# A change to a kernel

A Trainium2 kernel in raw Bass. Each change is traced through the code before it is run; then its result is given, and at the end why.

## The inputs

From the reference program:

~~~python
D_MODEL = 1024
BATCH = 1
SEQ = 256
DEPTH = 1
HEAD_DIM = 64
N_FOX_HEADS = D_MODEL // 128
N_DIFF_HEADS = D_MODEL // 256
DIFF_V_DIM = 2 * HEAD_DIM
FOX_WIDTH = N_FOX_HEADS * HEAD_DIM
DIFF_QK_WIDTH = N_DIFF_HEADS * 2 * HEAD_DIM
DIFF_WIDTH = N_DIFF_HEADS * DIFF_V_DIM
MIX_WIDTH = FOX_WIDTH + DIFF_WIDTH
FOX_Q0 = 0
FOX_K0 = FOX_Q0 + FOX_WIDTH
FOX_V0 = FOX_K0 + FOX_WIDTH
FOX_F0 = FOX_V0 + FOX_WIDTH
DIFF_Q0 = FOX_F0 + N_FOX_HEADS
DIFF_K0 = DIFF_Q0 + DIFF_QK_WIDTH
DIFF_V0 = DIFF_K0 + DIFF_QK_WIDTH
IN_WIDTH = DIFF_V0 + DIFF_WIDTH
BLOCK_Q = 128
NUM_BUCKETS = 32
MAX_DISTANCE = 128
N_EXPERTS = 32
TOP_K = 4
D_FF = D_MODEL
SWIGLU_ALPHA = 1.702
SWIGLU_LIMIT = 7.0
MOE_BLOCK = 256
PLE_DIM = 256
NORM_EPS = 1e-6
NEG_INF = -1e30
kernel_name = 'hybrid_fox_diffattn_moe_ple'
_drawn_inputs = setup_inputs
def setup_inputs(seed: int = 0) -> dict:
    key = jax.random.key(seed)
    ks = jax.random.split(key, 26)
    f32 = jnp.float32
    nrm = lambda k, shape, s: jax.random.normal(k, shape, f32) * s
    gain = lambda k, shape: 1.0 + 0.02 * jax.random.normal(k, shape, f32)
    return {
        'x': nrm(ks[0], (BATCH, SEQ, D_MODEL), 1.0),
        'p': nrm(ks[1], (DEPTH, BATCH, SEQ, PLE_DIM), 1.0),
        'rel_bias': nrm(ks[2], (NUM_BUCKETS, N_DIFF_HEADS), 0.3),
        'g_attn': gain(ks[3], (DEPTH, D_MODEL)),
        'w_in': nrm(ks[4], (DEPTH, D_MODEL, IN_WIDTH), D_MODEL ** -0.5),
        'b_f': 3.0 + 0.5 * jax.random.normal(ks[5], (DEPTH, N_FOX_HEADS), f32),
        'g_fox_q': gain(ks[6], (DEPTH, HEAD_DIM)),
        'g_fox_k': gain(ks[7], (DEPTH, HEAD_DIM)),
        'g_diff_q': gain(ks[8], (DEPTH, HEAD_DIM)),
        'g_diff_k': gain(ks[9], (DEPTH, HEAD_DIM)),
        'lambda_q1': nrm(ks[10], (DEPTH, HEAD_DIM), 0.1),
        'lambda_k1': nrm(ks[11], (DEPTH, HEAD_DIM), 0.1),
        'lambda_q2': nrm(ks[12], (DEPTH, HEAD_DIM), 0.1),
        'lambda_k2': nrm(ks[13], (DEPTH, HEAD_DIM), 0.1),
        'g_subln': gain(ks[14], (DEPTH, DIFF_V_DIM)),
        'w_out': nrm(ks[15], (DEPTH, MIX_WIDTH, D_MODEL), MIX_WIDTH ** -0.5),
        'g_mlp': gain(ks[16], (DEPTH, D_MODEL)),
        'w_router': nrm(ks[17], (DEPTH, D_MODEL, N_EXPERTS), D_MODEL ** -0.5),
        'b_router': nrm(ks[18], (DEPTH, N_EXPERTS), 0.01),
        'w1': nrm(ks[19], (DEPTH, N_EXPERTS, D_MODEL, 2 * D_FF), D_MODEL ** -0.5),
        'b1': nrm(ks[20], (DEPTH, N_EXPERTS, 2 * D_FF), 0.01),
        'w2': nrm(ks[21], (DEPTH, N_EXPERTS, D_FF, D_MODEL), D_FF ** -0.5),
        'b2': nrm(ks[22], (DEPTH, N_EXPERTS, D_MODEL), 0.01),
        'g_ple': gain(ks[23], (DEPTH, D_MODEL)),
        'w_ple_gate': nrm(ks[24], (DEPTH, D_MODEL, D_MODEL), D_MODEL ** -0.5),
        'w_ple_proj': nrm(ks[25], (DEPTH, PLE_DIM, D_MODEL), PLE_DIM ** -0.5),
    }
def setup_inputs(seed=0):
    import zlib
    import numpy as np
    out = dict(_drawn_inputs(seed))
    spreads = {}
    factors = {'g_fox_q': 5.014,
     'g_fox_k': 5.149,
     'lambda_q1': 6.816,
     'g_subln': 2.746,
     'b1': 8.0,
     'b2': 8.0,
     'g_ple': 200.0,
     'b_router': 2.892}
    for name, (base, spread) in spreads.items():
        noise = np.random.default_rng([zlib.crc32(name.encode()), seed]).standard_normal(out[name].shape)
        drawn = base * np.exp(spread * noise) if base else spread * noise
        out[name] = __import__('jax').numpy.asarray(drawn.astype(out[name].dtype))
    for name, factor in factors.items():
        out[name] = (out[name] * factor).astype(out[name].dtype)
    return out
~~~

## The kernel

This version passes the check below. Parts that the changes do not touch are left out, as marked.

~~~python
import numpy as np
import concourse.bass as bass
from concourse import mybir
from concourse.alu_op_type import AluOpType as ALU
from contextlib import ExitStack
F32 = mybir.dt.float32
I32 = mybir.dt.int32
U32 = mybir.dt.uint32
ACT = mybir.ActivationFunctionType
X = mybir.AxisListType.X
P = 128
T = 256
TT = T // P
D = 1024
KD = D // P
FOX_HEADS, DIFF_HEADS, HD, DV = 8, 4, 64, 128
AUG = HD + 2
FOX_F0 = 3 * FOX_HEADS * HD
GROUP = 512
GROUP_COL = [0, 512, 1024, FOX_F0 + 8, FOX_F0 + 520, FOX_F0 + 1032]
# ... lines 21 to 27 left out
BUCKETS, VROW = 32, 384
E = 32
TOPK = 4
SLOTS = 64
MORE = T // SLOTS - 1
EXTRA = T * TOPK // SLOTS
ITEMS = E + EXTRA
COLS = ITEMS + 2
RING = 12
CH = 2048
ORDER = ([("proj", 0), ("cum", 0)]
         + [s for u in range(1, 5) for s in (("proj", u), ("qkT", u - 1))]
         + [("proj", 5), ("sc", 0), ("sc", 1)]
         + [("proj", 6), ("pt", 0), ("pt", 1), ("sc", 2), ("sc", 3)]
         + [("proj", 7), ("qkT", 6), ("pv", 0), ("pv", 1), ("pt", 2), ("pt", 3), ("sc", 4), ("sc", 5)]
# ... lines 43 to 51 stand in the diff
    return bass.AP(ap.tensor, ap.offset, dims)
class Turns:
    def __init__(self, eng, sem):
        self.eng, self.sem, self.n, self.base = eng, sem, 0, 0
    def step(self, ins):
        ins.then_inc(self.sem, 1)
        self.n += 1
    def link(self, ins):
        self.step(ins)
        self.eng.wait_ge(self.sem, self.base + self.n)
def build(nc, a, out):
    with ExitStack() as ctx:
        def sb(name, shape, dt=F32):
            return ctx.enter_context(nc.sbuf_tensor(name, shape, dt))
        def sem(name):
            return ctx.enter_context(nc.semaphore(name))
        ring = sb("ring", [P, RING, CH])
        wide = sb("wide", [P, KD, D])
        hres = sb("hres", [P, TT, D])
        xn = sb("xn", [P, TT, D])
        aT = sb("aT", [P, KD, T])
        junk = aT[:, :, :].rearrange("p k t -> p (k t)").rearrange("p (h n) -> p h n", h=TT)
        ident = sb("ident", [P, P])
        upper = sb("upper", [P, P])
        ones = sb("ones", [P, P])
# ... lines 77 to 83 stand in the diff
            v = small[:, col[0]:col[0] + n]
            col[0] += n
            return v if len(shape) == 1 else v.rearrange("p (a b) -> p a b", a=shape[0])
        ssq, rstd, mhalf = cut(TT), cut(TT), cut(8)
        gains = cut(6)
        gq66, gk66, gq2, gk2, gsub, one = (gains[:, i:i + 1] for i in range(6))
        bf, z, zn, ze, logf = cut(8), cut(TT, 8), cut(TT, 8), cut(TT, 8), cut(TT, 8)
        cpos, cneg = cut(TT, 8), cut(TT, 8)
# ... lines 92 to 98 stand in the diff
            v = arena[:, off:off + n]
            if len(shape) == 2:
                v = v.rearrange("p (a b) -> p a b", a=shape[0])
            if len(shape) == 3:
                v = v.rearrange("p (a b c) -> p a b c", a=shape[0], b=shape[1])
            return v
        qkn = [at(0, 8, AUG), at(528, 8, AUG)]
        qkn_flat = [at(0, GROUP), at(528, GROUP)]
        fqT, fkT = at(1056, 8, T), at(3104, 8, T)
        vrow = at(1056, DIFF_HEADS, VROW)
        bucket = at(2592, VROW)
        relb = at(2976, DIFF_HEADS)
        lamv = at(2984, 4, HD)
        lamp = at(3240, 2, HD)
        grow = at(3368, P)
        dqT, dkT = at(5152, 4, T), at(6176, 4, T)
        fv, dv = at(7200, TT, GROUP), at(8224, TT, GROUP)
        t5 = at(9248, DIFF_HEADS, T)
        fmask = at(10272, T)
        S = [at(10528, VROW), at(10912, VROW)]
        PT = [at(11296, VROW), at(11680, VROW)]
        sq = at(12064, GROUP)
        b1r, b2r = at(1056, 2 * D), at(3104, D)
# ... lines 122 to 124 left out
        def take(*shape):
            v = at(o[0], *shape)
            o[0] += int(np.prod(shape))
            return v
# ... lines 129 to 131 left out
        outs = take(2, 512)
        Sel, SG, SGT = take(TT, 2 * SLOTS), take(TT, 3 * SLOTS), take(2, T)
        expert1 = take(2 * SLOTS)
# ... lines 135 to 146 stand in the diff
        ints = sb("ints", [1, EXTRA + 1], I32)
        Y = [ctx.enter_context(nc.psum_tensor(f"sum{i}", [P, 512], F32)) for i in range(4)]
        H = ctx.enter_context(nc.psum_tensor("hidden", [P, 1024], F32))
        GB = ctx.enter_context(nc.psum_tensor("tokens", [P, 512], F32))
        TB = ctx.enter_context(nc.psum_tensor("outputs", [P, 512], F32))
        B = Y + [H[:, 0:512], H[:, 512:1024], GB, TB]
        skew = nc.dram_tensor("skew", (P, DIFF_HEADS * VROW), F32, kind="Internal").ap()
        names = """consts_made mhalf_made gain_ones gain_scaled masked_bucket vec_loaded head_loaded wf_loaded router_loaded
            gcols_T gcols_ready vrow_T vrow_ready skew_stored t5_loaded
            sums_ready mean_ready pow_done xn_ready xT_done xT_ready
            f_done z_ready fe_ready logf_ready cum_done c_ready lam_ready lam_exp
# ... lines 158 to 164 stand in the diff
            dve_turn act_turn pool_turn""".split()
        s = {n: sem(n) for n in names}
        x_loaded = [sem(f"x_loaded{i}") for i in range(TT)]
# ... lines 168 to 173 left out
        def unit_free(eng, u):
            if u in QK_UNITS:
                eng.wait_ge(s["qk_scaled"], QK_UNITS.index(u) + 1)
            else:
                eng.wait_ge(s["v_copied"], V_UNITS.index(u) + 1)
        turned_after, n_turned = {}, 0
        for step, i in ORDER:
# ... lines 181 to 183 left out
        for step, i in ORDER:
# ... lines 185 to 236 left out
        def _(pool):
# ... lines 238 to 257 left out
            def power(src, dst):
                nonlocal k
                k += 1
                pool.wait_ge(s["mean_ready"], k)
# ... lines 262 to 302 stand in the diff
                              (gsub, "g_subln")):
                act.dma_start(dst, a[name].rearrange("a p -> p a")).then_inc(s["head_loaded"], 16)
            for i, name in enumerate(("lambda_q1", "lambda_k1", "lambda_q2", "lambda_k2")):
                act.dma_start(lamv[:, i, :], bass.AP(a[name].tensor, a[name].offset,
                                                     [[0, P], [1, HD]])).then_inc(s["head_loaded"], 16)
            act.dma_start(wr[:, :, :], rows(a["w_router"][0])).then_inc(s["router_loaded"], 16)
            act.wait_ge(s["vrow_T"], 1)
# ... lines 310 to 321 stand in the diff
            tn.link(c.activation(ze, zn, ACT.Exp))
            c.activation(ze, ze, ACT.Ln, bias=one).then_inc(s["fe_ready"], 1)
            def tr_copy(j, dst, src, scale):
# ... lines 325 to 331 stand in the diff
                if step == "proj":
# ... lines 333 to 363 left out
                elif step == "pv" and i >= 8:
                    act.wait_ge(s["pv_done"], i + 1)
# ... lines 366 to 372 stand in the diff
                        tr_copy(j, aT[:, 4 * i:4 * i + 4, tt * P:(tt + 1) * P],
# ... lines 374 to 387 stand in the diff
                for i in range(2):
                    act.wait_ge(s["glu_ready"], 2 * p + (i + 1))
                    c.activation(sig, glu, ACT.Sigmoid, scale=ALPHA).then_inc(s["sig_ready"], 1)
                    if i == 0:
                        act.wait_ge(s["sgt_done"], p + 1)
                        c.copy(SGT.rearrange("p a t -> p (a t)"), GB[:, :]).then_inc(s["sgt_taken"], 1)
                    act.wait_ge(s["hT_done"], 2 * p + (i + 1))
                    c.copy(hT.rearrange("p k c -> p (k c)"), TB[:, :]).then_inc(s["hT_taken"], 1)
# ... lines 396 to 404 stand in the diff
        @block.tensor
        def _(pe):
            mm, tr = nc.tensor.matmul, nc.tensor.transpose
            pe.wait_ge(s["consts_made"], 2)
            pe.wait_ge(s["vec_loaded"], 16 * 5)
            tr(B[0][:, 0:3 * KD], grow[0:3 * KD, :], ident[0:3 * KD, 0:3 * KD]).then_inc(s["gcols_T"], 1)
            pe.wait_ge(s["masked_bucket"], 1)
            for h in range(DIFF_HEADS):
# ... lines 413 to 428 stand in the diff
                for k in range(KD):
                    ins = mm(B[6][:, 8 * tt:8 * tt + 8], aT[:, k, tt * P:(tt + 1) * P], wf[:, k, :],
# ... lines 431 to 433 left out
            def bank_turn():
# ... lines 435 to 440 stand in the diff
                    if i == 0:
                        pe.wait_ge(s["gcols_ready"], 1)
# ... lines 443 to 496 left out
                elif step == "pv":
# ... lines 498 to 506 left out
                        pe.wait_ge(s["v_copied"], 2 if i < 8 else 4)
# ... lines 508 to 513 stand in the diff
                        bank = bank_turn()
                        for b in range(4):
                            ins = tr(bank[:, b * P:(b + 1) * P], xn[:, tt, (4 * i + b) * P:(4 * i + b + 1) * P],
# ... lines 517 to 569 stand in the diff
                        ins = mm(GB[:, k * P:(k + 1) * P], xn[:, tt, (4 * b + k) * P:(4 * b + k + 1) * P],
                                 Sel[:, tt, :], start=(k == 0 and tt == 0), stop=(tt == 1), skip_group_check=True)
                ins.then_inc(s["gath_done"], 1)
            def combine():
                for q in range(4):
                    tt, half = q // 2, q % 2
# ... lines 576 to 586 stand in the diff
                for i in range(2):
# ... lines 588 to 650 left out
            for q in range(4):
                tt, half = q // 2, q % 2
                for k in range(2):
# ... lines 654 to 660 stand in the diff
                pe.wait_ge(s["xT_ready"], 8 + max(q + 1, 2 * tt + 2))
# ... lines 662 to 666 left out
        def _(dve):
            v = nc.vector
# ... lines 669 to 677 stand in the diff
                n_pow += 1
# ... lines 679 to 699 stand in the diff
                dve.wait_ge(s["head_loaded"], 16 * 11)
                tn.link(v.tensor_tensor(lamp, lamv[:, 0:4:2, :], lamv[:, 1:4:2, :], ALU.mult))
                v.tensor_reduce(lam[:, 0:2], lamp, X, ALU.add).then_inc(s["lam_ready"], 1)
# ... lines 703 to 709 stand in the diff
            dve.wait_ge(s["f_done"], 1)
# ... lines 711 to 723 left out
            for step, i in ORDER:
# ... lines 725 to 743 left out
                elif step == "sc":
                    w, bank = S[i % 2], B[2 + i % 2]
                    dve.wait_ge(s["sc_done"], i + 1)
                    if 2 <= i < 10:
                        dve.wait_ge(s["turned"], turned_after["pt", i - 2])
                    elif i >= 10:
                        dve.wait_ge(s["turned"], turned_after["pt", i // 2 + 3])
                    if i == 0:
                        dve.wait_ge(s["consts_made"], 3)
                    if i == 8:
                        dve.wait_ge(s["t5_loaded"], 16)
                    bias = fmask if i < 8 else t5[:, (i - 8) // 2, :]
                    v.tensor_tensor(w[:, 0:P], bank[:, 0:P], bias[:, P:T], ALU.add)
                    v.tensor_tensor(w[:, P:VROW], bank[:, P:VROW], bias, ALU.add).then_inc(s["sc_masked"], 1)
# ... lines 758 to 761 left out
                elif step == "pt" and i < 8:
                    dve.wait_ge(s["exp_done"], 2 * i + 2)
                    tn.link(v.reciprocal(rsum[:, i % 2, :], esum[:, i % 2, :]))
# ... lines 765 to 773 stand in the diff
                                           in1=S[0][:, P:VROW], op0=ALU.mult,
                                           op1=ALU.add).then_inc(s["comb_ready"], 1)
                    dve.wait_ge(s["comb_ready"], i - 7)
                elif step == "pv":
                    bank, n = B[6 + i % 2], HD if i < 8 else DV
                    if i < 8:
                        dve.wait_ge(s["pv_done"], i + 1)
                        r, c0 = rsum[:, i % 2, :], i * HD
                    else:
# ... lines 783 to 853 stand in the diff
            def four(t, n):
# ... lines 855 to 862 left out
            def bias_of(i):
                v.tensor_copy(expert1.rearrange("p (i c) -> p i c", i=2),
                              spread(Eall[:, bass.ds(i, 2)], 2, SLOTS)).then_inc(s["expert_ready"], 1)
            def take_tokens(b):
# ... lines 867 to 881 stand in the diff
            with dve.Fori(0, pairs) as p:
# ... lines 883 to 903 left out
            for q in range(4):
                tt, half = q // 2, q % 2
                h = hres[:, tt, half * 512:(half + 1) * 512]
                v.tensor_tensor(h, Y[q][:, :], h, ALU.add).then_inc(s["y_taken"], 1)
            def embedding():
# ... lines 909 to 915 stand in the diff
# ... lines 916 to 925 left out
    table = np.zeros((BUCKETS + 1, VROW), np.float32)
# ... lines 927 to 935 left out
        table[bucket, n] = 1.0
# ... lines 937 to 950 left out
~~~

## The check

Each version is built for the chip and then run in the instruction-level simulator with its race detector on. The run must end, and the outputs must be finite and agree with the reference within bounds. A version can fail by a data race, a semaphore race, a deadlock, NaN or inf, wrong values, a read of memory that it has not written, or a refusal by the build. The simulator fills memory that was never written with NaN and refuses most reads of bytes that still belong to an earlier tile.

## Change 1, to the kernel above

~~~diff
--- before.py
+++ after.py
@@ -43,9 +43,10 @@
          + [("proj", 8), ("qkT", 7), ("pv", 2), ("pv", 3), ("pt", 4), ("pt", 5), ("sc", 6), ("sc", 7)]
          + [("proj", 9), ("qkT", 8), ("pv", 4), ("pv", 5), ("pt", 6), ("pt", 7)]
          + [("proj", 10), ("qkT", 9), ("pv", 6), ("pv", 7), ("sc", 8), ("sc", 9)]
-         + [("proj", 11), ("pt", 8), ("sc", 10), ("sc", 11)]
-         + [("mix", 0), ("pt", 9), ("sc", 12), ("sc", 13), ("pv", 8), ("pt", 10), ("sc", 14), ("sc", 15), ("pv", 9),
-            ("pt", 11), ("pv", 10), ("pv", 11), ("mix", 1)])
+         + [("proj", 11), ("pt", 8), ("sc", 10), ("sc", 11), ("mix", 0), ("out", 0)]
+         + [("pv", 8), ("pt", 9), ("sc", 12), ("sc", 13), ("out", 1)]
+         + [("pv", 9), ("pt", 10), ("sc", 14), ("sc", 15), ("out", 2)]
+         + [("pv", 10), ("pt", 11), ("out", 3), ("pv", 11), ("mix", 1)])
 def spread(ap, axis, n):
     dims = [list(d) for d in ap.ap]
     dims.insert(axis, [0, n])
@@ -77,7 +78,7 @@
         gcols = sb("gcols", [P, 3 * KD])
         wf = sb("wf", [P, KD, FOX_HEADS])
         wr = sb("wr", [P, KD, E])
-        small = sb("small", [P, 224])
+        small = sb("small", [P, 226])
         col = [0]
         def cut(*shape):
             n = int(np.prod(shape))
@@ -92,7 +93,7 @@
         ms, qr = cut(8), cut(8)
         lam, zlow = cut(6), cut(TT, 8)
         nmax, esum, rsum, nl = cut(2, 2), cut(2, 2), cut(2, 2), cut(2)
-        dms, dr = cut(2), cut(2)
+        dms, dr, dr2 = cut(2), cut(2), cut(2)
         arena = sb("arena", [P, 12576])
         def at(off, *shape):
             n = int(np.prod(shape))
@@ -135,12 +136,13 @@
         P1i, Gi = take(TT, COLS), take(TT, COLS)
         iota1, iotae, iota16, iotap = take(SLOTS), take(E), take(EXTRA), take(1)
         lg, mx8, idxf, e4, es = take(TT, E), take(TT, 8), take(TT, 8), take(TT, 4), take(TT)
-        M, G, P1 = take(TT, E), take(TT, E), take(TT, E)
+        M = take(TT, E)
         oh, ohg = at(4128, TT, 4, E), at(4384, TT, 4, E)
         P1T, GT = at(0, T), at(256, T)
         cnt, extra, offs, over = at(512, 1), at(513, 1), at(514, MORE), at(518, MORE)
-        Er, Eall, Bneg = at(522, MORE, EXTRA), at(570, COLS), at(620, COLS)
+        Er, Eall, Bneg = at(522, MORE, EXTRA), at(570, COLS), at(620, EXTRA + 2)
         nv0 = at(670, TT)
+        mid_junk = at(5152, TT, D)
         brow = at(672, E)
         assert o[0] <= 12576, o[0]
         idx8 = sb("idx8", [P, TT, 8], U32)
@@ -158,7 +160,8 @@
             proj_done sq_ready qk_scaled v_copied qk_ready turned turned_copied
             sc_done sc_masked sc_max exp_done comb_ready pt_done pt_copied pv_done pv_taken dsum_ready
             mixT_done mixT_copied wout_loaded out_done res_ready
-            router_pe router_dve router_act tables_ready b_loaded b_used
+            logits_done top_ready mask_ready gate_exp ranks_done extra_ready byexpert_T byexpert_ready offs_done
+            items_ready tables_done tables_ready iotas_made b_loaded b_used
             b1_cleared chunk_used sel_ready sg_ready expert_ready gath_done gath_taken glu_ready sig_ready
             hid_ready hT_done hT_taken out_taken sgt_done sgt_taken comb_done
             gate_loaded tail_loaded y_taken pT_done pT_ready pp_done gate_done sigmoid_ready gated y_final stored
@@ -262,41 +265,48 @@
                 g.tensor_tensor(dst, src, mhalf[:, 0:src.shape[1]], ALU.pow).then_inc(s["pow_done"], 1)
             for pair in pows["norm"]:
                 power(*pair)
-            pool.wait_ge(s["skew_stored"], 16)
             n = DIFF_HEADS * VROW
             back = bass.AP(skew.tensor, skew.offset + P - 1, [[n - 1, P], [VROW, DIFF_HEADS], [1, T]])
-            pool.dma_start(t5, back).then_inc(s["t5_loaded"], 16)
             for step, i in ORDER:
+                if (step, i) == ("proj", 6):
+                    pool.wait_ge(s["skew_stored"], 16)
+                    pool.dma_start(t5, back).then_inc(s["t5_loaded"], 16)
                 if step == "proj" and i in QK_UNITS:
                     power(*pows["qk"][0])
                 if step == "pv" and i >= 8:
                     power(*pows["sub"][0])
-            pool.wait_ge(s["sc_done"], 8)
-            pool.wait_ge(s["pv_done"], 8)
+            pool.wait_ge(s["pv_done"], 12)
+            pool.wait_ge(s["sc_masked"], 16)
+            g.iota(iota1, [[1, SLOTS]], base=1, channel_multiplier=0,
+                   allow_small_or_imprecise_dtypes=True).then_inc(s["iotas_made"], 1)
+            g.iota(iotae, [[1, E]], base=0, channel_multiplier=0,
+                   allow_small_or_imprecise_dtypes=True).then_inc(s["iotas_made"], 1)
+            g.iota(iota16, [[1, EXTRA]], base=0, channel_multiplier=0,
+                   allow_small_or_imprecise_dtypes=True).then_inc(s["iotas_made"], 1)
+            g.iota(iotap, [[0, 1]], base=0, channel_multiplier=1,
+                   allow_small_or_imprecise_dtypes=True).then_inc(s["iotas_made"], 1)
             g.memset(b1r, 0.0).then_inc(s["b1_cleared"], 1)
             for pair in pows["norm"]:
                 power(*pair)
-            g.iota(iota1, [[1, SLOTS]], base=1, channel_multiplier=0,
-                   allow_small_or_imprecise_dtypes=True).then_inc(s["consts_made"], 1)
-            g.iota(iotae, [[1, E]], base=0, channel_multiplier=0,
-                   allow_small_or_imprecise_dtypes=True).then_inc(s["consts_made"], 1)
-            g.iota(iota16, [[1, EXTRA]], base=0, channel_multiplier=0,
-                   allow_small_or_imprecise_dtypes=True).then_inc(s["consts_made"], 1)
-            g.iota(iotap, [[0, 1]], base=0, channel_multiplier=1,
-                   allow_small_or_imprecise_dtypes=True).then_inc(s["consts_made"], 1)
             for pair in pows["norm"]:
                 power(*pair)
         @block.scalar
         def _(act):
             c = nc.scalar
             tn = Turns(act, s["act_turn"])
+            act.dma_start(bucket[0:BUCKETS + 1, :], a["buckets"]).then_inc(s["vec_loaded"], 16)
+            act.dma_start(relb[0:BUCKETS, :], a["rel_bias"]).then_inc(s["vec_loaded"], 16)
             for i, name in enumerate(("g_attn", "g_mlp", "g_ple")):
                 act.dma_start(grow[i * KD:(i + 1) * KD, :],
                               a[name][0].rearrange("(k p) -> k p", p=P)).then_inc(s["vec_loaded"], 16)
-            act.dma_start(relb[0:BUCKETS, :], a["rel_bias"]).then_inc(s["vec_loaded"], 16)
-            act.dma_start(bucket[0:BUCKETS + 1, :], a["buckets"]).then_inc(s["vec_loaded"], 16)
             act.dma_start(wf[:, :, :], rows(w_in[:, FOX_F0:FOX_F0 + 8])).then_inc(s["wf_loaded"], 16)
             act.dma_start(bf, bass.AP(a["b_f"].tensor, a["b_f"].offset, [[0, P], [1, 8]])).then_inc(s["wf_loaded"], 16)
+            def sums(tt, scratch):
+                c.activation(scratch[:, tt, :], hres[:, tt, :], ACT.Square,
+                             accum_out=ssq[:, tt:tt + 1]).then_inc(s["sums_ready"], 1)
+            for tt in range(TT):
+                act.wait_ge(x_loaded[tt], 16)
+                sums(tt, junk)
             act.wait_ge(s["gain_ones"], 1)
             for dst, name in ((gq66[0:HD], "g_fox_q"), (gk66[0:HD], "g_fox_k"), (gq2[0:HD], "g_diff_q"),
                               (gq2[HD:P], "g_diff_q"), (gk2[0:HD], "g_diff_k"), (gk2[HD:P], "g_diff_k"),
@@ -310,12 +320,6 @@
             for h in range(DIFF_HEADS):
                 ins = c.copy(vrow[:, h, :], B[2 + h][:, 0:VROW])
             ins.then_inc(s["vrow_ready"], 1)
-            def sums(first):
-                for tt in range(TT):
-                    first(tt)
-                    c.activation(junk[:, tt, :], hres[:, tt, :], ACT.Square,
-                                 accum_out=ssq[:, tt:tt + 1]).then_inc(s["sums_ready"], 1)
-            sums(lambda tt: act.wait_ge(x_loaded[tt], 16))
             act.wait_ge(s["lam_ready"], 1)
             c.activation(lam[:, 2:4], lam[:, 0:2], ACT.Exp).then_inc(s["lam_exp"], 1)
             act.wait_ge(s["z_ready"], 1)
@@ -325,7 +329,6 @@
                 act.wait_ge(s["turned"], j + 1)
                 c.activation(dst, src, ACT.Copy if isinstance(scale, float) else ACT.Identity,
                              scale=scale).then_inc(s["turned_copied"], 1)
-            act.wait_ge(s["head_loaded"], 16 * 11)
             act.wait_ge(s["gain_scaled"], 1)
             j = 0
             for step, i in ORDER:
@@ -366,7 +369,7 @@
                     act.wait_ge(s["pow_done"], powers_before[step, i])
                     for b in range(TT):
                         ins = c.activation(sq[:, b * DV:(b + 1) * DV], B[6 + i % 2][:, b * DV:(b + 1) * DV],
-                                           ACT.Square, accum_out=dms[:, b:b + 1])
+                                           ACT.Square, scale=rsum[:, 0, b:b + 1], accum_out=dms[:, b:b + 1])
                         ins.then_inc(s["dsum_ready"], 1)
                 elif step == "mix":
                     for tt in range(TT):
@@ -374,14 +377,12 @@
                                 TRB[j % 2][:, :].rearrange("p (h t) -> p h t", h=4), gsub if i else 1.0)
                         j += 1
             act.dma_start(brow[0:1, :], a["b_router"]).then_inc(s["router_loaded"], 16)
-            def after_out(tt):
+            for tt in range(TT):
                 act.wait_ge(s["res_ready"], 2 * tt + 2)
-                act.wait_ge(s["out_done"], 4)
-            sums(after_out)
-            act.wait_ge(s["router_dve"], 1)
-            for tt in range(TT):
+                sums(tt, mid_junk)
+                act.wait_ge(s["top_ready"], tt + 1)
                 c.activation(e4[:, tt, :], mx8[:, tt, 0:TOPK], ACT.Exp, bias=nv0[:, tt:tt + 1],
-                             accum_out=es[:, tt:tt + 1]).then_inc(s["router_act"], 1)
+                             accum_out=es[:, tt:tt + 1]).then_inc(s["gate_exp"], 1)
             act.wait_ge(s["tables_ready"], 1)
             n = act.value_load(ints[0:1, EXTRA:EXTRA + 1], min_val=0, max_val=EXTRA)
             with act.Fori(0, (n + 1) // 2 + E // 2) as p:
@@ -396,9 +397,9 @@
                     act.wait_ge(s["chunk_used"], 2 * RING * p + (i + 1) * RING)
                     c.copy(outs[0:SLOTS, i, :], TB[0:SLOTS, :])
                     c.copy(outs[SLOTS:P, 1 - i, :], TB[SLOTS:P, :]).then_inc(s["out_taken"], 1)
-            def after_moe(tt):
+            for tt in range(TT):
                 act.wait_ge(s["y_taken"], 2 * tt + 2)
-            sums(after_moe)
+                sums(tt, junk)
             for q in range(4):
                 act.wait_ge(s["gate_done"], q + 1)
                 c.activation(ring[:, q, 0:512], Y[q][:, :], ACT.Sigmoid).then_inc(s["sigmoid_ready"], 1)
@@ -413,16 +414,16 @@
                 ins = mm(B[2 + h][:, 0:VROW], spread(relb[0:BUCKETS + 1, h], 1, P), bucket[0:BUCKETS + 1, :],
                          start=True, stop=True)
             ins.then_inc(s["vrow_T"], 1)
-            def turn_x(k, banks, first):
-                for tt in range(TT):
-                    pe.wait_ge(s["xn_ready"], TT * k + tt + 1)
-                    for b in range(2):
-                        first(2 * tt + b)
-                        for j in range(4):
-                            ins = tr(banks[2 * tt + b][:, j * P:(j + 1) * P],
-                                     xn[:, tt, (4 * b + j) * P:(4 * b + j + 1) * P], ident[:, :])
-                        ins.then_inc(s["xT_done"], 1)
-            turn_x(0, B[2:6], lambda q: pe.wait_ge(s["vrow_ready"], 1))
+            def turn_x(k, tt, banks):
+                pe.wait_ge(s["xn_ready"], TT * k + tt + 1)
+                for b in range(2):
+                    for m in range(4):
+                        ins = tr(banks[2 * tt + b][:, m * P:(m + 1) * P],
+                                 xn[:, tt, (4 * b + m) * P:(4 * b + m + 1) * P], ident[:, :])
+                    ins.then_inc(s["xT_done"], 1)
+            pe.wait_ge(s["vrow_ready"], 1)
+            for tt in range(TT):
+                turn_x(0, tt, B[2:6])
             pe.wait_ge(s["wf_loaded"], 32)
             for tt in range(TT):
                 pe.wait_ge(s["xT_ready"], 2 * tt + 2)
@@ -435,6 +436,13 @@
                 if j >= 2:
                     pe.wait_ge(s["turned_copied"], j - 1)
                 return TRB[j % 2]
+            def project(q, part):
+                tt, half = q // 2, q % 2
+                for k in range(4 * part, 4 * part + 4):
+                    ins = mm(B[q][:, :], aT[:, k, tt * P:(tt + 1) * P], wide[:, k, half * 512:(half + 1) * 512],
+                             start=(k == 0), stop=(k == KD - 1))
+                if part:
+                    ins.then_inc(s["out_done"], 1)
             for step, i in ORDER:
                 if step == "proj":
                     g, tt = i // 2, i % 2
@@ -508,6 +516,15 @@
                     mm(bank[:, 0:n], w[:, 0:P], v[0], start=True, stop=True)
                     mm(bank[:, n:2 * n], w[:, P:T], v[0], start=True, stop=False)
                     mm(bank[:, n:2 * n], w[:, T:VROW], v[1], start=False, stop=True).then_inc(s["pv_done"], 1)
+                elif step == "out":
+                    if i == 0:
+                        pe.wait_ge(s["wout_loaded"], 16)
+                        pe.wait_ge(s["turned_copied"], turned_after["mix", 0])
+                    if i < 2:
+                        unit_free(pe, 10 + i)
+                    else:
+                        pe.wait_ge(s["sc_masked"], 13 + i)
+                    project(i, 0)
                 elif step == "mix":
                     pe.wait_ge(s["pv_taken"], 12 if i else 8)
                     for tt in range(TT):
@@ -517,53 +534,29 @@
                                      ident[:, :])
                         ins.then_inc(s["turned"], 1)
                         j += 1
-            pe.wait_ge(s["wout_loaded"], 16)
-            pe.wait_ge(s["turned_copied"], j)
-            for q, bank in enumerate((B[0], B[1], B[2], B[3])):
-                tt, half = q // 2, q % 2
-                for k in range(KD):
-                    ins = mm(bank[:, :], aT[:, k, tt * P:(tt + 1) * P], wide[:, k, half * 512:(half + 1) * 512],
-                             start=(k == 0), stop=(k == KD - 1))
-                ins.then_inc(s["out_done"], 1)
-            turn_x(1, B[4:8], lambda q: None)
-            pe.wait_ge(s["router_loaded"], 32)
-            pe.wait_ge(s["res_ready"], 4)
-            for tt in range(TT):
+            def router(tt):
                 pe.wait_ge(s["xT_ready"], 4 + 2 * tt + 2)
                 for k in range(KD):
-                    mm(B[0][:, tt * E:(tt + 1) * E], aT[:, k, tt * P:(tt + 1) * P], wr[:, k, :],
-                       start=(k == 0), stop=False)
-                ins = mm(B[0][:, tt * E:(tt + 1) * E], ones[0:1, :], brow[0:1, :], start=False, stop=True)
-            ins.then_inc(s["router_pe"], 1)
-            pe.wait_ge(s["router_dve"], 2)
-            mm(B[1][:, 0:E], upper[:, :], M[:, 0, :], start=True, stop=True)
-            mm(B[1][:, E:2 * E], ones[:, :], M[:, 0, :], start=True, stop=False)
-            mm(B[1][:, E:2 * E], upper[:, :], M[:, 1, :], start=False, stop=True)
-            mm(B[1][0:E, 2 * E:2 * E + 1], M[:, 0, :], ones[:, 0:1], start=True, stop=False)
-            mm(B[1][0:E, 2 * E:2 * E + 1], M[:, 1, :], ones[:, 0:1], start=False, stop=True) \
-                .then_inc(s["router_pe"], 1)
-            pe.wait_ge(s["router_dve"], 3)
-            for q, src in enumerate((P1, G)):
-                for tt in range(TT):
-                    ins = tr(B[2][0:E, q * T + tt * P:q * T + (tt + 1) * P], src[:, tt, :], ident[:, :])
-            ins.then_inc(s["router_pe"], 1)
-            mm(B[3][0:E, 0:1], upper[0:E, 0:E], extra[0:E, :], start=True, stop=True)
-            mm(B[3][0:1, 1:2], ones[0:E, 0:1], extra[0:E, :], start=True, stop=True).then_inc(s["router_pe"], 1)
-            pe.wait_ge(s["router_dve"], 4)
-            for tt in range(TT):
-                mm(B[4][:, tt * COLS:(tt + 1) * COLS], P1T[0:E, tt * P:(tt + 1) * P], Eall[0:E, :],
-                   start=True, stop=False)
-                mm(B[4][:, tt * COLS:(tt + 1) * COLS], ones[0:E, :], Bneg[0:E, :], start=False, stop=True)
-                mm(B[4][:, (TT + tt) * COLS:(TT + tt + 1) * COLS], GT[0:E, tt * P:(tt + 1) * P], Eall[0:E, :],
-                   start=True, stop=True)
-            mm(B[5][0:1, 0:EXTRA], iotap[0:E, :], Eall[0:E, E:ITEMS], start=True, stop=True) \
-                .then_inc(s["router_pe"], 1)
-            pe.wait_ge(s["b_loaded"], 32)
-            for q in range(4):
-                tt, half = q // 2, q % 2
-                ins = mm(Y[q][:, :], GT[0:E, tt * P:(tt + 1) * P], b2r[0:E, half * 512:(half + 1) * 512],
-                         start=True, stop=False, skip_group_check=True)
-            ins.then_inc(s["b_used"], 1)
+                    mm(B[tt][:, 0:E], aT[:, k, tt * P:(tt + 1) * P], wr[:, k, :], start=(k == 0), stop=False)
+                mm(B[tt][:, 0:E], ones[0:1, :], brow[0:1, :], start=False, stop=True).then_inc(s["logits_done"], 1)
+            pe.wait_ge(s["turned_copied"], j)
+            project(0, 1)
+            project(1, 1)
+            project(2, 1)
+            turn_x(1, 0, B[4:8])
+            project(3, 1)
+            pe.wait_ge(s["router_loaded"], 32)
+            pe.wait_ge(s["res_ready"], 2)
+            router(0)
+            turn_x(1, 1, B[4:8])
+            router(1)
+            pe.wait_ge(s["mask_ready"], 2)
+            mm(B[2][:, 0:E], upper[:, :], M[:, 0, :], start=True, stop=True)
+            mm(B[2][:, E:2 * E], ones[:, :], M[:, 0, :], start=True, stop=False)
+            mm(B[2][:, E:2 * E], upper[:, :], M[:, 1, :], start=False, stop=True)
+            mm(B[2][0:E, 2 * E:2 * E + 1], M[:, 0, :], ones[:, 0:1], start=True, stop=False)
+            mm(B[2][0:E, 2 * E:2 * E + 1], M[:, 1, :], ones[:, 0:1], start=False, stop=True) \
+                .then_inc(s["ranks_done"], 1)
             def gather(b):
                 for k in range(4):
                     for tt in range(TT):
@@ -576,11 +569,35 @@
                     ins = mm(Y[q][:, :], SGT[:, half, tt * P:(tt + 1) * P], outs[:, half, :],
                              start=False, stop=False, skip_group_check=True)
                 ins.then_inc(s["comb_done"], 1)
-            pe.wait_ge(s["tables_ready"], 1)
             pe.wait_ge(s["sel_ready"], 1)
             gather(0)
+            for q, table in enumerate((P1i, Gi)):
+                for tt in range(TT):
+                    ins = tr(B[4][0:E, q * T + tt * P:q * T + (tt + 1) * P], table[:, tt, 0:E], ident[:, :])
+            ins.then_inc(s["byexpert_T"], 1)
+            pe.wait_ge(s["extra_ready"], 1)
+            mm(B[5][0:E, 0:1], upper[0:E, 0:E], extra[0:E, :], start=True, stop=True)
+            mm(B[5][0:1, 1:2], ones[0:E, 0:1], extra[0:E, :], start=True, stop=True).then_inc(s["offs_done"], 1)
             pe.wait_ge(s["gath_taken"], 1)
             gather(1)
+            pe.wait_ge(s["b_loaded"], 32)
+            pe.wait_ge(s["byexpert_ready"], 1)
+            for q in range(4):
+                tt, half = q // 2, q % 2
+                ins = mm(Y[q][:, :], GT[0:E, tt * P:(tt + 1) * P], b2r[0:E, half * 512:(half + 1) * 512],
+                         start=True, stop=False, skip_group_check=True)
+            ins.then_inc(s["b_used"], 1)
+            pe.wait_ge(s["items_ready"], 1)
+            w = EXTRA + 2
+            for tt in range(TT):
+                mm(TB[:, tt * w:(tt + 1) * w], P1T[0:E, tt * P:(tt + 1) * P], Eall[0:E, E:COLS],
+                   start=True, stop=False)
+                mm(TB[:, tt * w:(tt + 1) * w], ones[0:E, :], Bneg[0:E, :], start=False, stop=True)
+                mm(TB[:, (TT + tt) * w:(TT + tt + 1) * w], GT[0:E, tt * P:(tt + 1) * P], Eall[0:E, E:COLS],
+                   start=True, stop=True)
+            mm(TB[0:1, 4 * w:4 * w + EXTRA], iotap[0:E, :], Eall[0:E, E:ITEMS], start=True, stop=True) \
+                .then_inc(s["tables_done"], 1)
+            pe.wait_ge(s["tables_ready"], 1)
             n = pe.value_load(ints[0:1, EXTRA:EXTRA + 1], min_val=0, max_val=EXTRA)
             pairs = (n + 1) // 2 + E // 2
             with pe.Fori(0, pairs) as p:
@@ -654,7 +671,8 @@
                     ins = mm(B[4 + q][:, :], pT[:, k, tt * P:(tt + 1) * P], wp[:, k, half * 512:(half + 1) * 512],
                              start=(k == 0), stop=(k == 1))
             ins.then_inc(s["pp_done"], 1)
-            turn_x(2, Y, lambda q: pe.wait_ge(s["y_taken"], q + 1))
+            for tt in range(TT):
+                turn_x(2, tt, Y)
             pe.wait_ge(s["gate_loaded"], 16)
             for q in range(4):
                 tt, half = q // 2, q % 2
@@ -669,9 +687,6 @@
             tn = Turns(dve, s["dve_turn"])
             v.memset(gains, 1.0).then_inc(s["gain_ones"], 1)
             v.memset(relb[BUCKETS:BUCKETS + 1, :], NEG).then_inc(s["masked_bucket"], 1)
-            dve.wait_ge(s["gcols_T"], 1)
-            v.tensor_copy(gcols[:, :], B[0][:, 0:3 * KD]).then_inc(s["gcols_ready"], 1)
-            dve.wait_ge(s["gcols_ready"], 1)
             n_pow = 0
             def request(ins):
                 nonlocal n_pow
@@ -679,21 +694,17 @@
                 ins.then_inc(s["mean_ready"], 1)
             def mean(dst, src, n):
                 request(v.tensor_scalar(dst, src, 1.0 / n, EPS, ALU.mult, ALU.add))
-            def norm(k, banks, between):
-                for tt in range(TT):
-                    dve.wait_ge(s["sums_ready"], TT * k + tt + 1)
-                    mean(ssq[:, tt:tt + 1], ssq[:, tt:tt + 1], D)
-                first = n_pow - TT
-                for tt in range(TT):
-                    dve.wait_ge(s["pow_done"], first + tt + 1)
-                    v.tensor_scalar(xn[:, tt, :], hres[:, tt, :], rstd[:, tt:tt + 1], None,
-                                    ALU.mult).then_inc(s["xn_ready"], 1)
-                between()
-                for q in range(4):
-                    tt, b = q // 2, q % 2
-                    dve.wait_ge(s["xT_done"], 4 * k + q + 1)
+            def norm_rows(k, tt):
+                dve.wait_ge(s["sums_ready"], TT * k + tt + 1)
+                mean(ssq[:, tt:tt + 1], ssq[:, tt:tt + 1], D)
+                dve.wait_ge(s["pow_done"], n_pow)
+                v.tensor_scalar(xn[:, tt, :], hres[:, tt, :], rstd[:, tt:tt + 1], None,
+                                ALU.mult).then_inc(s["xn_ready"], 1)
+            def norm_cols(k, tt, banks):
+                for b in range(2):
+                    dve.wait_ge(s["xT_done"], 4 * k + 2 * tt + b + 1)
                     v.tensor_tensor(aT[:, 4 * b:4 * b + 4, tt * P:(tt + 1) * P],
-                                    banks[q][:, :].rearrange("p (k t) -> p k t", k=4),
+                                    banks[2 * tt + b][:, :].rearrange("p (k t) -> p k t", k=4),
                                     spread(gcols[:, KD * k + 4 * b:KD * k + 4 * b + 4], 2, P),
                                     ALU.mult).then_inc(s["xT_ready"], 1)
             def head_constants():
@@ -703,7 +714,14 @@
                 v.tensor_scalar(gq66[0:HD], gq66[0:HD], HD ** -0.5, None, ALU.mult)
                 v.tensor_scalar(gq2, gq2, HD ** -0.5, None, ALU.mult)
                 v.tensor_scalar(gsub, gsub, 1.0 - LAM_INIT, None, ALU.mult).then_inc(s["gain_scaled"], 1)
-            norm(0, B[2:6], head_constants)
+            for tt in range(TT):
+                norm_rows(0, tt)
+            dve.wait_ge(s["gcols_T"], 1)
+            v.tensor_copy(gcols[:, :], B[0][:, 0:3 * KD]).then_inc(s["gcols_ready"], 1)
+            dve.wait_ge(s["gcols_ready"], 1)
+            for tt in range(TT):
+                norm_cols(0, tt, B[2:6])
+            head_constants()
             dve.wait_ge(s["lam_exp"], 1)
             tn.link(v.tensor_tensor(lam[:, 4:5], lam[:, 3:4], lam[:, 2:3], ALU.subtract))
             tn.link(v.tensor_scalar(lam[:, 5:6], lam[:, 4:5], -LAM_INIT, None, ALU.add))
@@ -765,9 +783,8 @@
                 elif step == "pt":
                     dve.wait_ge(s["exp_done"], 4 * (i - 8) + 20)
                     tn.link(v.reciprocal(rsum, esum))
-                    v.tensor_scalar(nl, rsum[:, 1, :], lam[:, 5:6], None, ALU.mult)
-                    v.tensor_scalar(S[0][:, 0:P], S[0][:, 0:P], rsum[:, 0, 0:1], None, ALU.mult)
-                    tn.link(v.tensor_scalar(S[0][:, P:VROW], S[0][:, P:VROW], rsum[:, 0, 1:2], None, ALU.mult))
+                    tn.link(v.scalar_tensor_tensor(out=nl, in0=rsum[:, 1, :], scalar=lam[:, 5:6], in1=esum[:, 0, :],
+                                                   op0=ALU.mult, op1=ALU.mult))
                     v.scalar_tensor_tensor(out=S[0][:, 0:P], in0=S[1][:, 0:P], scalar=nl[:, 0:1],
                                            in1=S[0][:, 0:P], op0=ALU.mult, op1=ALU.add)
                     v.scalar_tensor_tensor(out=S[0][:, P:VROW], in0=S[1][:, P:VROW], scalar=nl[:, 1:2],
@@ -783,71 +800,55 @@
                         dve.wait_ge(s["dsum_ready"], 2 * (i - 8) + 2)
                         mean(dms, dms, DV)
                         dve.wait_ge(s["pow_done"], n_pow)
-                        r, c0 = dr, 512 + (i - 8) * DV
+                        tn.link(v.tensor_tensor(dr2, dr, rsum[:, 0, :], ALU.mult))
+                        r, c0 = dr2, 512 + (i - 8) * DV
                     v.tensor_tensor(xn[:, :, c0:c0 + n], bank[:, 0:2 * n].rearrange("p (t d) -> p t d", t=TT),
                                     spread(r, 2, n), ALU.mult).then_inc(s["pv_taken"], 1)
                     dve.wait_ge(s["pv_taken"], i + 1)
-            for q in range(4):
+            def residual(q):
                 tt, half = q // 2, q % 2
                 dve.wait_ge(s["out_done"], q + 1)
                 h = hres[:, tt, half * 512:(half + 1) * 512]
                 v.tensor_tensor(h, B[q][:, :], h, ALU.add).then_inc(s["res_ready"], 1)
-            norm(1, B[4:8], lambda: None)
-            dve.wait_ge(s["router_pe"], 1)
-            tn.link(v.tensor_copy(lg, B[0][:, 0:TT * E].rearrange("p (t e) -> p t e", t=TT)))
-            for tt in range(TT):
-                ins = v.max(mx8[:, tt, :], lg[:, tt, :])
-            tn.link(ins)
-            v.tensor_scalar(nv0, mx8[:, :, 0], -1.0, None, ALU.mult).then_inc(s["router_dve"], 1)
-            for tt in range(TT):
-                ins = v.max_index(idx8[:, tt, :], mx8[:, tt, :], lg[:, tt, :])
-            tn.link(ins)
-            tn.link(v.tensor_copy(idxf, idx8[:, :, :]))
-            dve.wait_ge(s["consts_made"], 7)
-            tn.link(v.tensor_tensor(oh, spread(spread(iotae, 1, TOPK), 1, TT), spread(idxf[:, :, 0:TOPK], 3, E),
-                                    ALU.is_equal))
-            v.tensor_reduce(M, oh.rearrange("p t j e -> p t e j"), X, ALU.add).then_inc(s["router_dve"], 1)
-            dve.wait_ge(s["router_act"], TT)
-            tn.link(v.reciprocal(es, es))
-            tn.link(v.tensor_tensor(e4, e4, spread(es, 2, TOPK), ALU.mult))
-            tn.link(v.tensor_tensor(ohg, oh, spread(e4, 3, E), ALU.mult))
-            v.tensor_reduce(G, ohg.rearrange("p t j e -> p t e j"), X, ALU.add)
-            dve.wait_ge(s["router_pe"], 2)
-            dve.wait_ge(s["router_dve"], 2)
-            v.tensor_tensor(P1, B[1][:, 0:TT * E].rearrange("p (t e) -> p t e", t=TT), M, ALU.mult)
-            tn.link(v.tensor_copy(cnt[0:E], B[1][0:E, 2 * E:2 * E + 1]))
-            for r in range(MORE):
-                ins = v.tensor_scalar(over[0:E, r:r + 1], cnt[0:E], float(SLOTS * (r + 1)), None, ALU.is_gt)
-            tn.link(ins)
-            v.tensor_reduce(extra[0:E], over[0:E], X, ALU.add).then_inc(s["router_dve"], 1)
+            def top(tt):
+                lgt, m8 = lg[:, tt, :], mx8[:, tt, :]
+                dve.wait_ge(s["logits_done"], tt + 1)
+                tn.link(v.tensor_copy(lgt, B[tt][:, 0:E]))
+                tn.link(v.max(m8, lgt))
+                v.tensor_scalar(nv0[:, tt:tt + 1], m8[:, 0:1], -1.0, None, ALU.mult).then_inc(s["top_ready"], 1)
+                tn.link(v.max_index(idx8[:, tt, :], m8, lgt))
+                tn.link(v.tensor_copy(idxf[:, tt, :], idx8[:, tt, :]))
+                o4 = oh[:, tt]
+                tn.link(v.tensor_tensor(o4, spread(iotae, 1, TOPK), spread(idxf[:, tt, 0:TOPK], 2, E),
+                                        ALU.is_equal))
+                v.tensor_reduce(M[:, tt, :], o4.rearrange("p j e -> p e j"), X, ALU.add).then_inc(s["mask_ready"], 1)
+            def gates(tt):
+                dve.wait_ge(s["gate_exp"], tt + 1)
+                tn.link(v.reciprocal(es[:, tt:tt + 1], es[:, tt:tt + 1]))
+                tn.link(v.tensor_scalar(e4[:, tt, :], e4[:, tt, :], es[:, tt:tt + 1], None, ALU.mult))
+                tn.link(v.tensor_tensor(ohg[:, tt], oh[:, tt], spread(e4[:, tt, :], 2, E), ALU.mult))
+                v.tensor_reduce(Gi[:, tt, 0:E], ohg[:, tt].rearrange("p j e -> p e j"), X, ALU.add)
+            residual(0)
+            residual(1)
+            norm_rows(1, 0)
+            residual(2)
+            norm_cols(1, 0, B[4:8])
+            residual(3)
+            norm_rows(1, 1)
+            dve.wait_ge(s["iotas_made"], 4)
+            top(0)
+            norm_cols(1, 1, B[4:8])
+            gates(0)
             v.memset(Eall, 0.0)
             tn.link(v.memset(Bneg[0:E], 0.0))
             v.tensor_copy(Eall[0:E, 0:E], ident[0:E, 0:E])
-            dve.wait_ge(s["router_dve"], 3)
-            dve.wait_ge(s["router_pe"], 4)
-            v.tensor_copy(arena[0:E, 0:2 * T], B[2][0:E, :])
-            v.tensor_copy(ints[0:1, EXTRA:EXTRA + 1], B[3][0:1, 1:2])
-            tn.link(v.tensor_tensor(offs[0:E, 0:1], B[3][0:E, 0:1], extra[0:E], ALU.subtract))
-            for r in range(1, MORE):
-                ins = v.tensor_scalar(offs[0:E, r:r + 1], offs[0:E, 0:1], float(r), None, ALU.add)
-            tn.link(ins)
-            for r in range(MORE):
-                ins = v.tensor_scalar(Er[0:E, r, :], iota16[0:E], offs[0:E, r:r + 1], over[0:E, r:r + 1],
-                                      ALU.is_equal, ALU.mult)
-            tn.link(ins)
-            tail, base = Eall[0:E, E:ITEMS], Bneg[0:E, E:ITEMS]
-            for r in range(MORE):
-                tn.link(v.tensor_tensor(tail, tail, Er[0:E, r, :], ALU.add))
-                ins = v.scalar_tensor_tensor(out=base, in0=Er[0:E, r, :], scalar=-float(SLOTS * (r + 1)), in1=base,
-                                             op0=ALU.mult, op1=ALU.add)
-                if r < MORE - 1:
-                    tn.link(ins)
-            ins.then_inc(s["router_dve"], 1)
-            dve.wait_ge(s["router_pe"], 5)
-            v.tensor_copy(P1i, B[4][:, 0:TT * COLS].rearrange("p (t i) -> p t i", t=TT))
-            v.tensor_copy(Gi, B[4][:, TT * COLS:2 * TT * COLS].rearrange("p (t i) -> p t i", t=TT))
-            v.tensor_copy(ints[0:1, 0:EXTRA], B[5][0:1, 0:EXTRA]).then_inc(s["tables_ready"], 1)
-            dve.wait_ge(s["tables_ready"], 1)
+            v.memset(outs, 0.0).then_inc(s["out_taken"], 2)
+            v.memset(SGT, 0.0).then_inc(s["sgt_taken"], 1)
+            top(1)
+            gates(1)
+            dve.wait_ge(s["ranks_done"], 1)
+            dve.wait_ge(s["mask_ready"], 2)
+            tn.link(v.tensor_tensor(P1i[:, :, 0:E], B[2][:, 0:TT * E].rearrange("p (t e) -> p t e", t=TT), M, ALU.mult))
             def of_pair(table, i):
                 cols = table[:, :, bass.ds(i, 2)]
                 return spread(cols, 3, SLOTS)
@@ -867,15 +868,45 @@
                 v.tensor_tensor(xsel[:, 4 * b:4 * b + 4, :], GB[:, :].rearrange("p (k c) -> p k c", k=4),
                                 spread(gcols[:, KD + 4 * b:KD + 4 * b + 4], 2, P),
                                 ALU.mult).then_inc(s["gath_taken"], 1)
-            v.memset(outs, 0.0).then_inc(s["out_taken"], 2)
-            v.memset(SGT, 0.0).then_inc(s["sgt_taken"], 1)
             select(0)
-            dve.wait_ge(s["sel_ready"], 1)
+            tn.link(v.tensor_copy(cnt[0:E], B[2][0:E, 2 * E:2 * E + 1]))
+            for r in range(MORE):
+                ins = v.tensor_scalar(over[0:E, r:r + 1], cnt[0:E], float(SLOTS * (r + 1)), None, ALU.is_gt)
+            tn.link(ins)
+            v.tensor_reduce(extra[0:E], over[0:E], X, ALU.add).then_inc(s["extra_ready"], 1)
+            dve.wait_ge(s["gath_done"], 1)
+            take_tokens(0)
+            dve.wait_ge(s["byexpert_T"], 1)
+            v.tensor_copy(arena[0:E, 0:2 * T], B[4][0:E, :]).then_inc(s["byexpert_ready"], 1)
             weigh(0)
             bias_of(0)
-            for b in range(2):
-                dve.wait_ge(s["gath_done"], b + 1)
-                take_tokens(b)
+            dve.wait_ge(s["gath_done"], 2)
+            take_tokens(1)
+            dve.wait_ge(s["extra_ready"], 1)
+            dve.wait_ge(s["offs_done"], 1)
+            v.tensor_copy(ints[0:1, EXTRA:EXTRA + 1], B[5][0:1, 1:2])
+            tn.link(v.tensor_tensor(offs[0:E, 0:1], B[5][0:E, 0:1], extra[0:E], ALU.subtract))
+            for r in range(1, MORE):
+                ins = v.tensor_scalar(offs[0:E, r:r + 1], offs[0:E, 0:1], float(r), None, ALU.add)
+            tn.link(ins)
+            for r in range(MORE):
+                ins = v.tensor_scalar(Er[0:E, r, :], iota16[0:E], offs[0:E, r:r + 1], over[0:E, r:r + 1],
+                                      ALU.is_equal, ALU.mult)
+            tn.link(ins)
+            tail, base = Eall[0:E, E:ITEMS], Bneg[0:E, 0:EXTRA]
+            for r in range(MORE):
+                v.tensor_tensor(tail, tail, Er[0:E, r, :], ALU.add)
+                ins = v.scalar_tensor_tensor(out=base, in0=Er[0:E, r, :], scalar=-float(SLOTS * (r + 1)), in1=base,
+                                             op0=ALU.mult, op1=ALU.add)
+                if r < MORE - 1:
+                    tn.link(ins)
+            ins.then_inc(s["items_ready"], 1)
+            dve.wait_ge(s["tables_done"], 1)
+            w = EXTRA + 2
+            v.tensor_copy(P1i[:, :, E:COLS], TB[:, 0:TT * w].rearrange("p (t i) -> p t i", t=TT))
+            v.tensor_copy(Gi[:, :, E:COLS], TB[:, TT * w:2 * TT * w].rearrange("p (t i) -> p t i", t=TT))
+            v.tensor_copy(ints[0:1, 0:EXTRA], TB[0:1, 4 * w:4 * w + EXTRA]).then_inc(s["tables_ready"], 1)
+            dve.wait_ge(s["tables_ready"], 1)
             n = dve.value_load(ints[0:1, EXTRA:EXTRA + 1], min_val=0, max_val=EXTRA)
             pairs = (n + 1) // 2 + E // 2
             before, per = tn.n, 4
@@ -909,7 +940,10 @@
                 dve.wait_ge(s["pT_done"], 1)
                 v.tensor_copy(pT, GB[:, :].rearrange("p (k t) -> p k t", k=2)).then_inc(s["pT_ready"], 1)
             embedding()
-            norm(2, Y, lambda: None)
+            for tt in range(TT):
+                norm_rows(2, tt)
+            for tt in range(TT):
+                norm_cols(2, tt, Y)
             dve.wait_ge(s["pp_done"], 1)
             for q in range(4):
                 tt, half = q // 2, q % 2
~~~

### Trace

1. The hunks in order.
- ORDER: adds `("out", 0..3)`, and moves pv 8 before pt 9, pv 9 before pt 10 and pv 10 before pt 11.
- `small` goes from 224 to 226 columns; `dr2` is new.
- Arena: G and P1 are dropped, Bneg is narrower, and `mid_junk` is at 5152..7200.
- Semaphores: router_pe/dve/act are replaced by named ones.
- Pool: the t5 load moves to proj 6; the iotas move earlier and increment `iotas_made`.
- ACT: the first sums move up, the square takes a scale, and the middle sums and gate exp merge into one loop.
- PE: `turn_x` is split by tt, `project` is split by part, and `router(tt)` and the table matmuls are reordered.
- DVE: `norm` is split into `norm_rows`/`norm_cols`, the combine is rescaled, and the residual, top, gates and tables are reordered.

2. ORDER and the rescaling. `nl` becomes rsum1 · lam[5] · esum0. S[0] stays unnormalised, and `dr2` = dr · rsum0 restores the factor. ACT squares with `scale=rsum[:, 0, b:b + 1]`, so dms is taken on normalised values. Could pt 9's reciprocal overwrite rsum before pv 8 reads it? pv 8 now precedes pt 9 on DVE, and DVE waits `dsum_ready` and `pv_taken` inside pv 8. pv 10 and pt 11 follow the same order. For S reuse, sc 10/11 wait for pt 8, sc 12/13 for pt 9 and sc 14/15 for pt 10, and each of those pt steps comes earlier in ORDER. Closed.

3. Small columns. `dr2` is two columns and `small` grows by two. Closed.

4. Partial projection banks. out 0 and out 1 write B[0] and B[1] after `unit_free(pe, 10)` and `unit_free(pe, 11)`. out 2 waits for `sc_masked` 15, which is sc 14, the last user of B[2]. out 3 waits for 16, which is sc 15 on B[3]. Part 0 reads aT k 0..3, written by mix 0 and waited on with `turned_after["mix", 0]`. Part 1 uses start=False for k 4..7, and between the parts no printed matmul writes B[q]. The load of w_out into `wide` sits in left-out lines.

5. Startup. ACT now runs `sums(tt, junk)` on x_loaded before `gain_ones`. DVE runs `norm_rows(0, 0)` with sums_ready 1 and `norm_rows(0, 1)` with sums_ready 2. Both precede `norm_cols`, so junk (which is aT) is finished before aT is written. ACT's dropped wait on head_loaded 176 is carried by `gain_scaled`, which DVE increments after its own wait for 16*11. gcols is copied after the row norms, and PE's proj 0 waits for gcols_ready. No cycle appears: ACT reaches vrow_T without needing DVE beyond gain_ones.

6. Pool iotas. Could they race ACT's `sq` write of pv 11, if their slots lie there? Pool's loop runs `power(*pows["sub"][0])` for pv 11 first. That waits for mean_ready, which DVE gives after `dsum_ready`, that is, after ACT's squares. Ordered.

7. Reuse of aT in the middle. `norm_cols(1, 0)` writes columns 0..127 while project(2, 1) and project(3, 1) read tt = 1, columns 128..255. The bytes are disjoint. project(0, 1) and project(1, 1) precede `turn_x(1, 0)` on PE, and the Trainium skill states that matmuls complete in program order. Banks 4 and 5 are free after `turned_copied` j; banks 6 and 7 are free after pv_taken 12. Closed.

8. The middle phase, counted on ACT. The merged loop reads `act.wait_ge(s["res_ready"], 2 * tt + 2)`, `sums(tt, mid_junk)`, `act.wait_ge(s["top_ready"], tt + 1)`, then the exp with `.then_inc(s["gate_exp"], 1)`. Before it sums_ready is 2.
- tt = 0: wait for res_ready 2, square, sums_ready 3, then wait for top_ready 1.
- tt = 1: wait for res_ready 4, square, sums_ready 4.
The second square stands behind the wait for top_ready 1 on the same engine stream.

9. Who raises top_ready to 1? Only `top(0)` on DVE. DVE's order is residual(0), residual(1), norm_rows(1, 0), residual(2), norm_cols(1, 0), residual(3), norm_rows(1, 1), the wait for iotas_made 4, then top(0).
- norm_rows(1, 0) waits for sums_ready 2*1+0+1 = 3, which is met.
- norm_cols(1, 0) waits for xT_done 5 and 6, which turn_x(1, 0) gives.
- residual(3) gives res_ready 4.
- norm_rows(1, 1) waits for sums_ready 2*1+1+1 = 4.

10. Can anything else bring sums_ready to 4? Its only printed increment is in `sums`, one per call: two at the start and one per trip of the middle loop, with the last two after the expert loop. The value stays at 3. ACT waits for top_ready 1, which is behind DVE's wait for sums_ready 4, and that increment is behind ACT's own wait. Could ACT pass its wait and run the next square? The wait blocks ACT's sequencer, and the Trainium skill gives ScalarE a strict FIFO queue. The cycle stands for any timing.

11. The other engines at that point. PE does `router(0)` after res_ready 2 and xT_ready 6, giving logits_done 1. It then stops in `turn_x(1, 1)` at xn_ready 4, which norm_rows(1, 1) would supply. Pool waits for the matching mean_ready. Neither can raise sums_ready or top_ready.

12. Later places, briefly. In the tail loop the tail update is unlinked, but the linked base update follows it in order on DVE. `w = EXTRA + 2` = 18 gives 4*18+16 = 88 columns of TB, inside one bank. P1i and Gi columns 0..31 come from the ranks and gates, 32..49 from TB. These come after the stop.

13. Weighing. No printed line before the middle norm shows a race or an unwritten read. The ACT/DVE cycle between top_ready 1 and sums_ready 4 is certain on every schedule, so the run should stop there, with the outputs never stored.

Verdict before the run: it deadlocks (chance of passing: 3 in 100).

### Result

The version failed with a data race.

~~~text
RaceCondition: Single-core race (core 0)
WRITE(arena) without proper synchronization with prior op READ(arena) that updates skew_stored to 16, but this WRITE only waited on skew_stored >= 0. The prior op is SDMA packets on SWDGE queue 0 (qPoolDynamic) engines 0,1,2,3,4,5,6,7,8,9,10,11,12,13,14,15 (#0 on engine 0).
Prior Instruction I-373 :  PL DMACopy wait:S[vrow_ready]>=1 out=[dt.float32@skew_set:[[1536, 128], [1, 1536]]] in=[dt.float32@arena_set+1056:[[12576, 128], [1, 1536]]] queue=qPoolDynamic mode=Copy oob_is_err=True cce_op=AluOpType.bypass single_packet=False ant_dge_precooked=False  update:S[skew_stored]+=16
Current Instruction I-464 : ACT Activation wait:S[turned]>=1 out=[dt.float32@arena_set+1056:[[12576, 66], [256, 4], [1, 128]]] in=[dt.float32@hidden_set:[[1024, 66], [1, 512]], 0, dt.float32@small_set+12:[[226, 66], [1, 1]], 0] func=ActivationFunctionType.Identity  update:S[turned_copied]++1
~~~

## Trying a fix

The prior op is Pool's queued DMA storing `vrow` (`at(1056, ...)`, 1536 columns) to `skew`; its completion adds 16 to `skew_stored`. The current op is ACT's `tr_copy` into `fqT`, also at 1056, which waits only for `turned`. Before the change, Pool passed `skew_stored` 16 ahead of every qk power, so the later transposes and copies stood behind the read. Moving that wait to `("proj", 6)` frees the earlier copies. ACT, the overwriter, needs the wait itself; placing it before ACT's ORDER loop leaves Pool's moved load alone.

A separate printed fault is mended too, per steps 8 to 10: ACT's second middle `sums` stands behind `top_ready` 1, which stands behind `sums_ready` 4. Both sums must precede the exp loop.

~~~diff
--- before.py
+++ after.py
@@ -331,4 +331,5 @@
                              scale=scale).then_inc(s["turned_copied"], 1)
             act.wait_ge(s["gain_scaled"], 1)
+            act.wait_ge(s["skew_stored"], 16)
             j = 0
             for step, i in ORDER:
@@ -381,4 +382,5 @@
                 act.wait_ge(s["res_ready"], 2 * tt + 2)
                 sums(tt, mid_junk)
+            for tt in range(TT):
                 act.wait_ge(s["top_ready"], tt + 1)
                 c.activation(e4[:, tt, :], mx8[:, tt, 0:TOPK], ACT.Exp, bias=nv0[:, tt:tt + 1],
~~~

The full count of 16 puts every ACT copy after the store's read. It adds no cycle, since the store needs only `vrow_ready`, which ACT gives earlier. Splitting the middle loop lets `sums_ready` reach 4 after `res_ready` 4, and both exps follow their `top_ready`. No count or space changes. The main risk is another fault in the reordered tables, or a left-out SP wait, that the early race hid; the printed waits otherwise close, so passing is likelier than not. Chance of passing: 77 in 100.

The patched version passed the check.

The pass shows that the patched version runs clean; neither hunk was run alone, nor the version on a chip, so the deadlock is not proven by a run. The wait cures the race but adds more order than needed: it also holds ACT's work for `proj` 0 and 1, and so puts back part of the order that moving Pool's wait had removed. The head of the first `qkT` step would do. The try's sentence that ACT "needs the wait itself" is too strong: ACT's write needs only to be ordered after the full count, and another engine's wait can carry that order, as Pool's did before the change. The try's chain from the powers to the copies rests on left-out lines.

## Why change 1 failed

The deciding rule is the Trainium skill's page on DMA: only the full completion count says that a DMA is done. Until the change, that count reached ACT only by way of Pool's wait, the powers and, likely, `pow_done`. A chip has the same hazard: ACT could overwrite bytes that the DMA has not yet read, and wrong bias would reach `t5`.

The trace in hindsight. No step visited Pool's moved wait. Step 1 recorded "the t5 load moves to proj 6" and step 6 then traced only the iotas. It was never asked what else `pool.wait_ge(s["skew_stored"], 16)` held back. ORDER puts `qkT` 0 well before `proj` 6.

Step 13's statement that nothing before the middle norm shows a race is false for that reason. Step 5 looked at startup waits, cycles and the reuse of `aT` as `junk`, but not at the reader of `vrow`. Its remark that ACT reaches `vrow_T` without needing DVE beyond `gain_ones` is also false: PE waits for DVE's `masked_bucket` before it gives `vrow_T`. That adds no cycle, since DVE raises it right after `gain_ones`.

Steps 8 to 10 stand by the printed code. The deadlock that they find lies later than the reported race and no run reached it, so step 13's statement that the run should stop there, and the verdict, named the wrong fault. The patched version does not have it, since both squares now precede the first `top_ready` wait.

To carry over. When a change moves a wait for a DMA's completion later on its queue, list the work that it used to hold back. For each buffer that the DMA reads, find the later writers of the same bytes, and for each that it writes, the later readers and writers. Then find the waits that still order them, directly or through another engine.
